# A change to a kernel

A Trainium2 kernel in raw Bass. Each change is traced through the code before it is run; then its result is given, and at the end why.

## The inputs

From the reference program:

~~~python
D_MODEL = 1024
BATCH = 1
SEQ = 1024
DEPTH = 1
N_META = 16
DN_HEAD_DIM = 128
DN_HEADS = D_MODEL // DN_HEAD_DIM
DN_KEY_DIM = DN_HEADS * DN_HEAD_DIM
DN_VAL_DIM = DN_HEADS * DN_HEAD_DIM
QKV_DIM = 2 * DN_KEY_DIM + DN_VAL_DIM
DN_CONV = 4
CHUNK = 64
LEAD_PAD = (-N_META) % CHUNK
POOL_GROUPS = 4
POOL_WINDOWS = (2, 4, 8, 16)
POOL_GROUP_DIM = D_MODEL // 8
POOL_WIDTH = POOL_GROUPS * POOL_GROUP_DIM
POOL_OUT_GROUP = D_MODEL // POOL_GROUPS
N_BRANCHES = 2
SPLIT_SIZES = (QKV_DIM, DN_VAL_DIM, DN_HEADS, DN_HEADS, POOL_WIDTH, N_BRANCHES * D_MODEL)
IN_DIM = QKV_DIM + DN_VAL_DIM + 2 * DN_HEADS + POOL_WIDTH + N_BRANCHES * D_MODEL
D_FF = 256 * ((8 * D_MODEL // 3 + 255) // 256)
FFN_CONV = 3
NORM_EPS = 1e-6
kernel_name = 'hybrid_gdn_pool_meta_block'
_drawn_inputs = setup_inputs
def setup_inputs(seed: int = 0) -> dict:
    key = jax.random.key(seed)
    ks = jax.random.split(key, 16)
    f32 = jnp.float32
    def normal(k, shape, scale):
        return jax.random.normal(k, shape, f32) * scale
    x = normal(ks[0], (BATCH, SEQ, D_MODEL), 1.0)
    meta_tokens = normal(ks[1], (N_META, D_MODEL), 1.0)
    norm_mix = 1.0 + normal(ks[2], (DEPTH, D_MODEL), 0.02)
    w_in = normal(ks[3], (DEPTH, D_MODEL, IN_DIM), D_MODEL ** -0.5)
    conv_qkv = normal(ks[4], (DEPTH, DN_CONV, QKV_DIM), DN_CONV ** -0.5)
    a_log = jnp.log(jax.random.uniform(ks[5], (DEPTH, DN_HEADS), f32, 1.0, 16.0))
    dt = jnp.exp(jax.random.uniform(ks[6], (DEPTH, DN_HEADS), f32, math.log(1e-3), math.log(1e-1)))
    dt_bias = dt + jnp.log(-jnp.expm1(-dt))
    head_norm = 1.0 + normal(ks[7], (DEPTH, DN_HEAD_DIM), 0.02)
    w_pool = normal(ks[8], (DEPTH, POOL_GROUPS, POOL_GROUP_DIM, POOL_OUT_GROUP), POOL_GROUP_DIM ** -0.5)
    pool_scale = 1.0 + normal(ks[9], (DEPTH, D_MODEL), 0.02)
    w_out = normal(ks[10], (DEPTH, D_MODEL, D_MODEL), D_MODEL ** -0.5)
    norm_ffn = 1.0 + normal(ks[11], (DEPTH, D_MODEL), 0.02)
    w_up = normal(ks[12], (DEPTH, D_MODEL, 2 * D_FF), D_MODEL ** -0.5)
    conv_ffn = normal(ks[13], (DEPTH, FFN_CONV, 2 * D_FF), FFN_CONV ** -0.5)
    w_down = normal(ks[14], (DEPTH, D_FF, D_MODEL), D_FF ** -0.5)
    norm_final = 1.0 + normal(ks[15], (D_MODEL,), 0.02)
    return {'x': x, 'meta_tokens': meta_tokens, 'norm_mix': norm_mix, 'w_in': w_in,
            'conv_qkv': conv_qkv, 'a_log': a_log, 'dt_bias': dt_bias, 'head_norm': head_norm,
            'w_pool': w_pool, 'pool_scale': pool_scale, 'w_out': w_out, 'norm_ffn': norm_ffn,
            'w_up': w_up, 'conv_ffn': conv_ffn, 'w_down': w_down, 'norm_final': norm_final}
def setup_inputs(seed=0):
    import zlib
    import numpy as np
    out = dict(_drawn_inputs(seed))
    spreads = {}
    factors = {'norm_mix': 3.842,
     'head_norm': 27.535,
     'pool_scale': 22.164,
     'norm_ffn': 15.14,
     'norm_final': 8.173}
    for name, (base, spread) in spreads.items():
        noise = np.random.default_rng([zlib.crc32(name.encode()), seed]).standard_normal(out[name].shape)
        drawn = base * np.exp(spread * noise) if base else spread * noise
        out[name] = __import__('jax').numpy.asarray(drawn.astype(out[name].dtype))
    for name, factor in factors.items():
        out[name] = (out[name] * factor).astype(out[name].dtype)
    return out
~~~

## The kernel

This version passes the check below. Parts that the changes do not touch are left out, as marked.

~~~python
from contextlib import ExitStack
import numpy as np
import concourse.bass as bass
from concourse import mybir
F32 = mybir.dt.float32
F32R = mybir.dt.float32r
ACT = mybir.ActivationFunctionType
ALU = mybir.AluOpType
AX_X = mybir.AxisListType.X
P = 128
D = 1024
SEQ = 1024
META = 16
KT = D // P
T = META + SEQ
HEADS = 8
CH = 128
# ... lines 18 to 23 left out
QKV_TILES = 3 * HEADS
# ... lines 25 to 35 left out
BLOCKS = [(0, 346), (346, 346), (692, T - 692)]
OBLOCKS = [(i * (TO // 3), TO // 3) for i in range(3)]
SUB = 16
BLKS = CH // SUB
# ... lines 40 to 46 stand in the diff
W_POOL = W_QKV + QKV_TILES
W_WPOOL = W_POOL + 4
W_ZG = W_WPOOL + 1
W_OUT = W_ZG + 3 * HEADS
# ... lines 51 to 54 left out
SLOTS = 3
# ... lines 56 to 64 left out
R_CONV, R_PSC, R_HN, R_CF = 0, 96, 104, 105
def constants():
    c = np.zeros((P, C_ALL), np.float32)
    r = np.arange(P)
# ... lines 69 to 78 stand in the diff
    return c
REC = ["P1", "V", "O", "SU", "OT"]
STEPS = ["P1", "TKN", "V", "TKB", "GROW", "KK", "TQ", "TKG", "O", "SU", "QK", "TQD", "OT"]
DOUBLING = []
for _n in range(len(LEVELS)):
    DOUBLING += [f"X{_n}", f"Y{_n}"]
STEPS += DOUBLING
LAST_Y = DOUBLING[-1]
TOP_X = DOUBLING[-2]
HALF = CH // 2
SQ = CH // 4
assert LEVELS == [SQ // 2, SQ, HALF] and SQ == 32
PREP_STEPS = [s for s in STEPS if s not in REC and s not in DOUBLING]
FORM = {"TKN": ("kn", 0), "TKB": ("kb", 1), "TQ": ("qn", 0), "TKG": ("kg", 1), "TQD": ("qd", 0)}
# ... lines 93 to 99 stand in the diff
assert [s for s in FIRST_PLAN if isinstance(s, str)] == PREP_STEPS
OUT_PLAN = [("unit", n, b) for b in range(3) for n in range(3)]
OUT_PLAN += [("unit", n, b) for n in (3, 4) for b in range(3)]
OUT_PLAN += [("unit", n, 0) for n in (5, 6, 7)]
OUT_PLAN += [("unit", 5, 1), ("back", 0), ("unit", 6, 1), ("forth", 0), ("back", 1)]
for _j, _unit in enumerate([("unit", 7, 1), ("unit", 5, 2), ("unit", 6, 2), ("unit", 7, 2), ("up", 0, 0),
# ... lines 106 to 122 left out
def hybrid_block(nc, x, meta_tokens, norm_mix, w_in, conv_qkv, a_log, dt_bias, head_norm, w_pool,
                 pool_scale, w_out, norm_ffn, w_up, conv_ffn, w_down, norm_final, consts, out):
    with ExitStack() as ctx:
        def sem(name):
            return ctx.enter_context(nc.semaphore(name))
# ... lines 128 to 143 left out
        cst = at("cst", [P, C_ALL], F32)
# ... lines 145 to 156 left out
        def plan(items, start=region):
            made, offset = [], start
            for name, shape, dt in items:
                size = 4 * int(np.prod(shape[1:]))
                made.append(at(name, shape, dt, offset))
                offset += size + (-size % 32)
            end[0] = offset
            return made
# ... lines 165 to 170 left out
            ("gtok", [P, NCH * HEADS], F32), ("gtmp", [P, 3, NCH * HEADS], F32)], end[0])
        after_gtmp = end[0]
        p_hi, p_lo, ybs = plan([
            ("p_hi", [P, 4, T], F32R), ("p_lo", [P, 4, T], F32R), ("ybs", [P, 2, TO], F32)], after_gtmp)
# ... lines 175 to 192 stand in the diff
            + [("ht", [P, KT, TO], F32)])
        yz, yg, yo = (yz0, yz1), (yg0, yg1), (yo0, yo1)
        h2, h2m = plan([("h2", [P, KT, D], F32), ("h2m", [HALO, D], F32)])
        after_h2 = end[0]
        xg, xv, cg, cv, sg = plan([
# ... lines 198 to 206 left out
        db = ctx.enter_context(nc.psum_tensor("db", [P, 4, 512], F32))
        mb = ctx.enter_context(nc.psum_tensor("mb", [P, 512], F32))
        qkv_d = nc.dram_tensor("qkv_d", [NCH * P, QKV_TILES * P], F32, kind="Internal").ap()
# ... lines 210 to 221 stand in the diff
            return f.unsqueeze(2).broadcast_to([P, n, P])
        def factor(kind, c):
            return fac[:, kind, bass.ds(c, 1), :].rearrange("p o h -> p (o h)")
        def first(n):
            return isinstance(n, int) and n == 0
        s_const = sem("s_const")
        s_zero = sem("s_zero")
# ... lines 229 to 260 left out
        s_spill = sem("s_spill")
# ... lines 262 to 273 left out
        s_ps = {n: sem(f"s_ps_{n}") for n in STEPS}
        s_ev = {n: sem(f"s_ev_{n}") for n in STEPS}
        s_bst = sem("s_bst")
        s_blk = sem("s_blk")
        s_sol = sem("s_sol")
        s_sst = sem("s_sst")
# ... lines 280 to 285 stand in the diff
        s_on = sem("s_on")
        s_ot = sem("s_ot")
        s_za = sem("s_za")
# ... lines 289 to 324 left out
        def heads(m, h):
            return m[:, h * HEADS // 2:(h + 1) * HEADS // 2, :]
        def dbank(name, h):
            return db[:, 2 * (STEPS.index(name) % 2) + h, :].rearrange("p (m c) -> p m c", m=HEADS // 2)
        def side(m):
            return slice(m % 2 * HALF, m % 2 * HALF + HALF)
        def tbank(b, n):
            return db[:, b, :].rearrange("p (k c) -> p k c", k=4)[:, :, 0:n]
        block = ctx.enter_context(nc.Block())
        @block.sync
        def _(sp):
            def load_w(n, src, i=0, per=3, wide=False):
                if n >= SLOTS:
                    sp.wait_ge(s_wlo, n - SLOTS + 1 + per * i)
                dst = w_raw[:, n % SLOTS, :]
                if not wide:
                    dst = dst.rearrange("p (k c) -> p k c", k=KT)
                sp.dma_start(dst, src).then_inc(s_w[n % SLOTS], 16)
# ... lines 343 to 345 left out
            sp.dma_start(gmix[0:META, :], norm_mix.broadcast_to([META, D])).then_inc(s_gmix, 16)
            sp.dma_start(xt[:, 1, :], x[0, 0:P, :]).then_inc(s_x[1], 16)
            sp.dma_start(gmix[META:, :], norm_mix.broadcast_to([P - META, D])).then_inc(s_gmix, 16)
            sp.dma_start(cst[:, C_ID:C_ID + P], consts[:, C_ID:C_ID + P]).then_inc(s_const, 16)
# ... lines 350 to 356 left out
            sp.dma_start(cst[:, P:], consts[:, P:]).then_inc(s_const, 16)
# ... lines 358 to 360 left out
            load_w(W_QKV + QKV_TILES - 1, cols(w_in, (QKV_TILES - 1) * P))
            for q, g in enumerate(GROUPS):
                load_w(W_POOL + q, cols(w_in, POOL_COL + g * P))
            sp.wait_ge(s_wlo, W_WPOOL - SLOTS + 1)
            sp.dma_start(w_raw[:, W_WPOOL % SLOTS, :].rearrange("p (g d) -> p g d", g=4),
                         w_pool[0].rearrange("g p d -> p g d")).then_inc(s_w[W_WPOOL % SLOTS], 16)
# ... lines 367 to 396 stand in the diff
            sp.dma_start(yl[:, :], yb_d[0:P, :]).then_inc(s_yl, 16)
            sp.wait_ge(s_form["qd"], 1)
            sp.wait_ge(s_vb, 1)
            load_tk(1)
            with sp.Fori(0, HEADS - 1) as i:
# ... lines 402 to 408 left out
                sp.dma_start(yl[:, :], yb_d[bass.ds(P + P * i, P), :]).then_inc(s_yl, 16)
# ... lines 410 to 412 left out
            def load_y(b, src, dst):
                o, w = OBLOCKS[b]
                sp.dma_start(dst[b % 2][:, :, :], src[:, o:o + w].rearrange("(k p) t -> p k t", p=P)
                             ).then_inc((s_ygin if dst is yg else s_yin)[b % 2], 16)
# ... lines 417 to 421 left out
            sp.wait_ge(s_ev["QK"], 2 * NCH)
            sp.wait_ge(s_ps["TQD"], 2 * NCH)
# ... lines 424 to 426 left out
            sp.wait_ge(s_ps[LAST_Y], 2 * (NCH - 1))
# ... lines 428 to 430 left out
            sp.wait_ge(s_ps["O"], 2 * NCH)
# ... lines 432 to 441 left out
            sp.dma_start(gffn[:, :], norm_ffn.broadcast_to([P, D])).then_inc(s_gffn, 16)
# ... lines 443 to 470 left out
        def _(pool):
            pool.memset(tiny[:, :], 0.0)
            pool.drain()
            pool.memset(eps_t, EPS).then_inc(s_zero, 1)
            pool.memset(prow[:, :, :], 0.0)
            pool.memset(ab_beta[:, :], 0.0)
            pool.memset(ab_g[:, :], 0.0).then_inc(s_zero, 1)
            pool.wait_ge(s_zero, 2)
# ... lines 479 to 481 left out
            def rows(v):
                return v.rearrange("o (i p) -> (o i) p", p=P)
            cf = conv_ffn.rearrange("o j (i p) -> (o j i) p", p=P)
            for dst, src in ((prow[0:R_PSC, 0, :], conv_qkv.rearrange("o j (i p) -> (o j i) p", p=P)),
# ... lines 486 to 488 left out
                pool.dma_start(dst, src).then_inc(s_prow, 16)
            def w_low(n, i=0, per=3):
                pool.wait_ge(s_whi, n + 1 + per * i)
                pool.tensor_tensor(w_lo[:, n % SLOTS, :], w_raw[:, n % SLOTS, :],
                                   w_hi[:, n % SLOTS, :].bitcast(F32), ALU.subtract).then_inc(s_wlo, 1)
# ... lines 494 to 497 left out
            pool.memset(pb[:, 0:16], 0.0).then_inc(s_zero, 1)
# ... lines 499 to 508 left out
            def mask(c):
                pool.tensor_tensor(nmx[:, :, :], per_head(factor(GCUM, c)),
                                   over_heads(cst[:, C_NEG:C_NEG + P]), ALU.add).then_inc(s_nm, 1)
            def state_parts(c):
                pool.tensor_tensor(kd[:, :, :], tk[:, HEADS:2 * HEADS, :], per_head(factor(FKD, c)),
# ... lines 514 to 528 stand in the diff
                    pool.tensor_tensor(out, low[:, j, j + 1:].unsqueeze(2).broadcast_to([n, rest, j + 1]),
                                       inv[:, j, 0:j + 1].unsqueeze(1).broadcast_to([n, rest, j + 1]), ALU.mult)
                    pool.drain()
                    t = pool.tensor_tensor(inv[:, j + 1:, 0:j + 1], inv[:, j + 1:, 0:j + 1], out, ALU.subtract)
                    if j < SUB - 2:
                        pool.drain()
# ... lines 535 to 548 stand in the diff
            for h in range(2):
                pool.memset(heads(st, h), 0.0).then_inc(s_ev["SU"], 1)
            with pool.Fori(0, HEADS) as i:
                pool.wait_ge(s_ev[LAST_Y], 2 * i + 2)
                mask(i + 1)
                substitute(i + 1)
                pool.wait_ge(s_ps["SU"], 2 * i + 2)
                pool.wait_ge(s_ps["OT"], 2 * i + 2)
# ... lines 557 to 570 left out
        def _(pe):
# ... lines 572 to 591 left out
            pe.wait_ge(s_const, 16)
# ... lines 593 to 635 left out
            for g in range(4):
                project(W_POOL + g, U_POOL + 3 * g)
                if g == 0:
                    turn(QKV_TILES - 1)
                    pe.wait_ge(s_const, 32)
# ... lines 641 to 652 left out
            def project_pool(q):
# ... lines 654 to 656 left out
                ws = slice(g * 2 * P + (j % 2) * P, g * 2 * P + (j % 2 + 1) * P)
                w1, w2 = (v[:, W_WPOOL % SLOTS, ws] for v in (w_hi, w_lo))
                for b, (o, w) in enumerate(OBLOCKS):
                    pe.wait_ge(s_gfree, U_WPOOL - 3 + 3 * j + b + 1)
                    u1, u2 = (v[:, g, OFF + o:OFF + o + w] for v in (p_hi, p_lo))
# ... lines 662 to 677 stand in the diff
                def product(a, b):
                    return lambda o, m: pe.matmul(o, a[:, m, :], b[:, m, :], start=True, stop=True)
                done = {n: (s_ev[n], 2 * (c - 1) if n in DOUBLING and n != LAST_Y else 2 * c) for n in STEPS}
                if name in FORM:
# ... lines 682 to 684 left out
                elif name == "GROW":
                    pe.wait_ge(s_gcp, c + 1)
                    each([], lambda o, m: pe.transpose(o, gcur[:, m:m + 1].broadcast_to([P, P]), ident))
                elif name == "KK":
                    each([done["TKN"], done["TKB"]], product(knt, kbt))
# ... lines 690 to 724 stand in the diff
                        pe.matmul(o, qdt[:, m, :], st[:, m, :], start=True, stop=False)
                        return pe.matmul(o, qkm[:, m, :], vv[:, m, :], start=False, stop=True)
                    each([done["V"], done["QK"], done["TQD"]], both)
                elif name == "SU":
# ... lines 729 to 735 left out
            pe.wait_ge(s_tm, QKV_TILES)
# ... lines 737 to 742 left out
            pe.wait_ge(s_ev["QK"], 2)
            pe.wait_ge(s_ev["TQD"], 2)
# ... lines 745 to 758 left out
            with pe.Fori(0, HEADS) as i:
                for k, name in enumerate(STEPS):
                    held = same_banks(name, STEPS[:k])
                    c = i if name in REC else i + 1
                    if not held:
                        freed = (LAST_Y, 2 * i)
                    elif held[-1] in REC:
                        freed = (held[-1], 2 * i + 2 if held[-1] == "SU" else 2 * i)
                    else:
                        freed = (held[-1], 2 * i if held[-1] in DOUBLING else 2 * i + 2)
# ... lines 769 to 861 left out
        def _(act):
# ... lines 863 to 988 left out
            for g, group in enumerate(GROUPS):
                act.wait_ge(s_g, 3 * (W_POOL + g))
                w_high(W_POOL + g + 2)
                for b, (o, w) in enumerate(BLOCKS):
# ... lines 993 to 995 left out
                    act.activation(px[:, 16 + o:16 + o + w], gb[:, b, 0:w], ACT.Copy).then_inc(s_gfree, 1)
# ... lines 997 to 1001 left out
                act.activation(p_hi[:, group, :], pool_out(group)[:, 16:], ACT.Copy).then_inc(s_phi, 1)
# ... lines 1003 to 1018 left out
            def copy_halves(name, dst, c):
                for h in range(2):
                    act.wait_ge(s_ps[name], 2 * c + h + 1)
                    act.activation(heads(dst, h), dbank(name, h), ACT.Copy).then_inc(s_ev[name], 1)
            def act_step(name, c):
# ... lines 1024 to 1027 left out
                elif name == "TQD":
                    copy_halves(name, qdt, c)
                elif name == "TKG":
                    copy_halves(name, kgt, c)
                elif name == "GROW":
# ... lines 1033 to 1038 stand in the diff
                    for h in range(2):
                        act.wait_ge(s_ps[name], 2 * c + h + 1)
                        act.activation(heads(ots, h), dbank(name, h), ACT.Square).then_inc(s_osq, 1)
                        act.activation(heads(orx, h), dbank(name, h), ACT.Copy).then_inc(s_ev[name], 1)
# ... lines 1043 to 1045 left out
                elif name == "OT":
                    copy_halves(name, ots, c)
                    act.wait_ge(s_ev[name], 2 * c + 2)
                    act.dma_start(ot_d[:, bass.ds(c * P, P)].rearrange("(h d) t -> d h t", d=P),
                                  ots[:, :, :]).then_inc(s_ot, 16)
            act.wait_ge(s_spill, 16 * QKV_TILES)
# ... lines 1052 to 1056 left out
            def gates(u, i):
                t, b = divmod(u, 3)
                o, w = OBLOCKS[b]
                if t == 0:
                    act.wait_ge(s_z, 3 * i + b + 1)
                    act.activation(zs[:, o:o + w], gb[:, b, 0:w], ACT.Sigmoid).then_inc(s_zsig, 1)
                else:
                    if t == 1:
                        act.wait_ge(s_yg, 16 * i + 16)
                    elif b == 0:
                        act.wait_ge(s_zg, i + 1)
                        act.dma_start(za_d[bass.ds(i * P, P), :], zs[:, :]).then_inc(s_za, 16)
                    act.wait_ge(s_g, U_ZG + 6 * i + 3 * (t - 1) + b + 1)
                    act.activation(gs[:, o:o + w], gb[:, b, 0:w], ACT.Sigmoid).then_inc(s_gfree, 1)
                if b == 2:
                    w_high(W_ZG + 3 + t, i)
                if u == 8:
                    act.wait_ge(s_gg, i + 1)
                    act.dma_start(yg_d[bass.ds(i * P, P), :], gs[:, :]).then_inc(s_yg, 16)
# ... lines 1076 to 1084 left out
            def y_high(b):
                o, w = OBLOCKS[b]
                for hf in range(2):
                    ks = slice(4 * hf, 4 * hf + 4)
                    act.wait_ge(s_y1, 2 * b + hf + 1)
                    act.activation(u_hi[:, ks, o:o + w], yo[b % 2][:, ks, :], ACT.Copy).then_inc(s_yhi, 1)
            def high2(j):
                n, c0 = (HALO, 0) if j == 0 else (P, HALO + (j - 1) * P)
                for h in range(2):
                    act.wait_ge(s_hnt, 2 * j + h + 1)
                    act.activation(u_hi[:, 4 * h:4 * h + 4, c0:c0 + n], tbank(2 + h, n), ACT.Copy).then_inc(s_u2hi, 1)
# ... lines 1096 to 1123 left out
            def take(j, before, i=0):
                dst = xg if j % 2 == 0 else xv
# ... lines 1126 to 1180 left out
        def _(dve):
            def drain():
                dve.drain()
# ... lines 1184 to 1192 left out
            for j in range(KT + 1):
# ... lines 1194 to 1196 left out
                for h in range(2):
                    dve.wait_ge(s_uhi, 2 * j + h + 1)
                    dst = slice(4 * h, 4 * h + 4), slice(c0, c0 + n)
# ... lines 1200 to 1237 left out
            def cumulate():
# ... lines 1239 to 1243 left out
                drain()
                dve.tensor_tensor(gtmp[:, 0, :], mb[:, 360:360 + NCH * HEADS], gflat(GCUM), ALU.subtract).then_inc(s_gsb, 1)
            def factors():
                dve.wait_ge(s_exp, 1)
                dve.reciprocal(ssq[:, 0:2 * HEADS, :], ssq[:, 0:2 * HEADS, :])
                drain()
# ... lines 1250 to 1257 left out
                drain()
                dve.tensor_tensor(fac[:, FQD], fac[:, FQ], eg, ALU.mult)
                dve.tensor_tensor(fac[:, FKG], fac[:, FKB], eg, ALU.mult).then_inc(s_fac, 1)
                drain()
            def scaled(f, n, src, kind, c):
                dve.tensor_tensor(form[:, n], tk[:, src * HEADS:(src + 1) * HEADS, :], per_head(factor(kind, c)),
                                  ALU.mult).then_inc(s_form[f], 1)
# ... lines 1265 to 1269 left out
            for q, g in enumerate(GROUPS):
# ... lines 1271 to 1273 left out
                src = px
                for k in range(g + 1):
                    dst = (pa, pb)[k % 2]
                    dve.tensor_tensor(dst[:, 16:], src[:, 16:], src[:, 16 - 2 ** k:16 + T - 2 ** k], ALU.add)
                    drain()
                    src = dst
                dst = pool_out(g)
                dve.tensor_scalar(dst[:, 16:], src[:, 16:], 1.0 / WINDOWS[g], None, ALU.mult)
                drain()
                dve.tensor_tensor(dst[:, 16:32], dst[:, 16:32], cst[:, C_INV + 16 * g:C_INV + 16 * g + 16], ALU.mult)
                drain()
                dve.tensor_tensor(dst[:, 16:], dst[:, 16:], px[:, 16:], ALU.subtract).then_inc(s_pw, 1)
                dve.wait_ge(s_phi, q + 1)
                dve.tensor_tensor(p_lo[:, g, :], dst[:, 16:], p_hi[:, g, :].bitcast(F32),
                                  ALU.subtract).then_inc(s_plo, 1)
                drain()
# ... lines 1290 to 1293 left out
                elif q == 2:
                    forms_first(0)
            def halves(name, turns, op, out_sem):
# ... lines 1297 to 1304 stand in the diff
                elif name == "TKB":
                    halves(name, c, lambda h: dve.tensor_copy(heads(kbt, h), dbank(name, h)), s_ev[name])
                elif name == "GROW":
                    dve.wait_ge(s_nm, c + 1)
                    halves(name, c, lambda h: dve.tensor_tensor(heads(ex, h), dbank(name, h), heads(nmx, h),
                                                                ALU.subtract), s_ev[name])
                elif name == "KK":
                    for h in range(2):
                        dve.wait_ge(s_dec, 2 * c + h + 1)
                        dve.wait_ge(s_ps[name], 2 * c + h + 1)
                        dve.tensor_tensor(heads(at_m, h), dbank(name, h), heads(ex, h), ALU.mult).then_inc(s_ev[name], 1)
                    scaled("qn", 0, 0, FQ, c)
                    scaled("kg", 1, 1, FKG, c)
                elif name == "TQ":
                    dve.wait_ge(s_ps[name], 2 * c + 2)
                    scaled("qd", 0, 0, FQD, c)
# ... lines 1321 to 1326 stand in the diff
                        for m in range(2):
                            t = dve.tensor_copy(heads(nmx, h)[HALF:, m::2, 0:HALF],
                                                dbank(name, h)[side(m), m::2, 0:HALF])
                        t.then_inc(s_ev[name], 1)
                elif name == LAST_Y:
                    for h in range(2):
                        dve.wait_ge(s_ps[name], 2 * (c - 1) + h + 1)
# ... lines 1334 to 1367 stand in the diff
                    halves(name, c, lambda h: dve.tensor_tensor(heads(orx, h), heads(vb, h), dbank(name, h),
                                                                ALU.subtract), s_ev[name])
                elif name == "O":
                    dve.wait_ge(s_ps[name], 2 * c + 2)
                    dve.tensor_tensor(st[:, :, :], st[:, :, :], per_head(factor(EGT, c)), ALU.mult)
                    dve.wait_ge(s_osq, 2 * c + 2)
                    dve.tensor_reduce(oss, ots[:, :, :], AX_X, ALU.add).then_inc(s_oss, 1)
                elif name == "SU":
                    drain()
# ... lines 1377 to 1380 left out
            def output_scale(c):
                dve.wait_ge(s_ort, c + 1)
                dve.reciprocal(orr, orr)
                drain()
                dve.wait_ge(s_ev["O"], 2 * c + 2)
                dve.tensor_tensor(orx[:, :, :], orx[:, :, :], per_head(orr), ALU.mult).then_inc(s_on, 1)
            for name in PREP_STEPS:
# ... lines 1388 to 1394 stand in the diff
                if t == 0:
                    dve.wait_ge(s_zsig, 3 * i + b + 1)
                    dve.scalar_tensor_tensor(zs[:, o:o + w], zs[:, o:o + w], gain(R_HN, 1), gb[:, b, 0:w],
                                             ALU.mult, ALU.mult).then_inc(s_zfree, 1)
                elif u == 5:
                    dve.wait_ge(s_gfree, U_ZG + 6 * i + 3)
                    dve.tensor_tensor(zs[:, :], zs[:, :], gs[:, :], ALU.mult).then_inc(s_zg, 1)
                elif u == 8:
                    dve.wait_ge(s_gfree, U_ZG + 6 * i + 6)
                    dve.wait_ge(s_yl, 16 * i + 16)
                    dve.tensor_tensor(gs[:, :], gs[:, :], yl[:, :], ALU.mult).then_inc(s_gg, 1)
            dve.wait_ge(s_ev["SU"], 2)
# ... lines 1407 to 1421 left out
            dve.tensor_reduce(oss, ots[:, :, :], AX_X, ALU.add).then_inc(s_oss, 1)
            output_scale(NCH - 1)
            def y_low(b):
# ... lines 1425 to 1429 left out
                drain()
                for ks in FEATURE_HALVES:
                    dve.tensor_tensor(yo[s][:, ks, :], yo[s][:, ks, :], yg[s][:, ks, :], ALU.add).then_inc(s_y1, 1)
                for hf, ks in enumerate(FEATURE_HALVES):
                    dve.wait_ge(s_yhi, 2 * b + hf + 1)
                    dve.tensor_tensor(u_lo[:, ks, o:o + w], yo[s][:, ks, :], u_hi[:, ks, o:o + w].bitcast(F32),
                                      ALU.subtract).then_inc(s_y, 1)
            for b in range(len(OBLOCKS)):
                y_low(b)
            def residual(j):
                n = HALO if j == 0 else P
                for h in range(2):
                    dst = h2m[:, h * 512:(h + 1) * 512] if j == 0 else h2[:, j - 1, h * 512:(h + 1) * 512]
                    dve.wait_ge(s_h2x[j // 3], 32 if j < 3 else 16)
                    dve.wait_ge(s_h2T, 2 * j + h + 1)
                    dve.tensor_tensor(dst, dst, db[0:n, h, :], ALU.add).then_inc(s_h2, 1)
            def scale2(j):
# ... lines 1447 to 1449 left out
                drain()
                dve.scalar_tensor_tensor(hx[0:n, j % 2, :], h2m[:, :] if j == 0 else h2[:, j - 1, :], nss[0:n, j:j + 1],
                                         gffn[0:n, :], ALU.mult, ALU.mult).then_inc(s_hx, 1)
            dve.wait_ge(s_gffn, 16)
            def low2(j):
                n, c0 = (HALO, 0) if j == 0 else (P, HALO + (j - 1) * P)
                for h in range(2):
                    dve.wait_ge(s_u2hi, 2 * j + h + 1)
                    dst = slice(4 * h, 4 * h + 4), slice(c0, c0 + n)
# ... lines 1459 to 1505 left out
            def add_down(i, u0, u1):
                for u in range(u0, u1):
                    t, half = divmod(u, 2)
                    dve.wait_ge(s_dn, 16 * i + u + 1)
                    dst = h2[:, t, half * 512:(half + 1) * 512]
# ... lines 1511 to 1562 left out
~~~

## The check

Each version is built for the chip and then run in the instruction-level simulator with its race detector on. The run must end, and the outputs must be finite and agree with the reference within bounds. A version can fail by a data race, a semaphore race, a deadlock, NaN or inf, wrong values, a read of memory that it has not written, or a refusal by the build. The simulator fills memory that was never written with NaN and refuses most reads of bytes that still belong to an earlier tile.

## Change 1, to the kernel above

~~~diff
--- before.py
+++ after.py
@@ -40,7 +40,7 @@
 LEVELS = [16, 32, 64]
 C_ID, C_CUM, C_NEG = 0, P, 2 * P
 C_LV = 3 * P
-C_INV = C_LV + len(LEVELS) * P
+C_INV = C_LV + 32
 C_ALL = C_INV + 4 * 16
 W_AB = 0
 W_QKV = 1
@@ -69,10 +69,7 @@
     c[:, C_ID:C_ID + P] = np.eye(P)
     c[:, C_CUM:C_CUM + P] = r[:, None] <= r[None, :]
     c[:, C_NEG:C_NEG + P] = np.where(r[:, None] > r[None, :], -NEG, 0.0)
-    def level(z):
-        return ((r[:, None] // z % 2 == 1) & (r[None, :] // z == r[:, None] // z - 1)).astype(np.float32)
-    for n, z in enumerate(LEVELS):
-        c[:, C_LV + n * P:C_LV + (n + 1) * P] = level(z)
+    c[:, C_LV:C_LV + SQ] = (r[:, None] // SUB % 2 == 1) & (r[None, :SQ] // SUB == 0)
     for g, w in enumerate(WINDOWS):
         c[:, C_INV + g * 16:C_INV + g * 16 + w] = np.float32(w) / np.arange(1, w + 1, dtype=np.float32)
         c[:, C_INV + g * 16 + w:C_INV + (g + 1) * 16] = 1.0
@@ -93,7 +90,7 @@
 PIECES = [(0, 3), (3, 6), (6, 8)]
 FEATURE_HALVES = slice(0, KT // 2), slice(KT // 2, KT)
 FILLS = {"P1": 2, "TKN": 0, "V": 1, "TKB": 0, "GROW": 1, "KK": 2, "TQ": 2, "TKG": 2, "O": 2, "SU": 2, "QK": 1,
-         "TQD": 1, "OT": 5, "X0": 1, "Y0": 2, "X1": 1, "Y1": 1, "X2": 0, "Y2": 1}
+         "TQD": 1, "OT": 2, "X0": 1, "Y0": 2, "X1": 2, "Y1": 2, "X2": 1, "Y2": 1}
 assert sum(FILLS.values()) == 9 * len(PIECES) and FILLS["P1"] < len(PIECES)
 FIRST_PLAN = ["TKN", ("pool", 0), "TKB", ("pool", 1), "GROW", ("pool", 2), ("pool", 3), "KK", ("pool", 4), "TQ",
               ("pool", 5), ("pool", 6), ("pool", 7), "TKG", "QK", "TQD"]
@@ -175,18 +172,20 @@
         xt, xs, gmix, prow = plan([
             ("xt", [P, 3, D], F32), ("xs", [P, 2, D], F32), ("gmix", [P, D], F32), ("prow", [P, 3, P], F32)],
             after_gtmp)
-        names = ["knt", "qnt", "kbt", "nmx", "ex", "at_m", "bd"]
+        names = ["knt", "qnt", "kbt", "nmx", "ex", "at_m"]
         live = ["qdt", "kgt", "kd", "vb", "qkm", "rr", "vv", "st", "ots"]
-        (tk, form, knt, qnt, kbt, nmx, ex, at_m, bd, blk, sol, upd, zs, gs, yl, qdt, kgt, kd, vb, qkm, rr, vv,
-         st, ots) = plan(
+        (tk, form, knt, qnt, kbt, nmx, ex, at_m, bds, rrs, tth, blk, sol, upd, zs, gs, yl, qdt, kgt, kd, vb, qkm, rr,
+         vv, st, ots) = plan(
             [("tk", [P, QKV_TILES, P], F32), ("form", [P, 2, HEADS, P], F32)]
             + [(n, [P, HEADS, P], F32) for n in names]
+            + [("bds", [P, HEADS, SQ], F32), ("rrs", [P, HEADS, SQ], F32), ("tth", [HALF, HEADS, HALF], F32)]
             + [("blk", [BLKS * HEADS, SUB * SUB], F32), ("sol", [BLKS * HEADS, SUB * SUB], F32),
                ("upd", [BLKS * HEADS, SUB * SUB // 4], F32),
                ("zs", [P, TO], F32), ("gs", [P, TO], F32), ("yl", [P, TO], F32)]
             + [(n, [P, HEADS, P], F32) for n in live])
         orx = vb
-        tt_m = kbt
+        xms = nmx[:, :, HALF:HALF + SQ]
+        tts = nmx[:, :, HALF + SQ:P]
         bw = OBLOCKS[0][1]
         yz0, yo0, yg0, yz1, yg1, yo1, ht = plan(
             [(n, [P, KT, bw], F32) for n in ("yz0", "yo0", "yg0", "yz1", "yg1", "yo1")]
@@ -210,12 +209,12 @@
         yb_d = nc.dram_tensor("yb_d", [D, TO], F32, kind="Internal").ap()
         za_d = nc.dram_tensor("za_d", [D, TO], F32, kind="Internal").ap()
         yg_d = nc.dram_tensor("yg_d", [D, TO], F32, kind="Internal").ap()
-        blk_d = nc.dram_tensor("blk_d", [BLKS * HEADS, SUB * SUB], F32, kind="Internal").ap()
-        sol_d = nc.dram_tensor("sol_d", [BLKS * HEADS, SUB * SUB], F32, kind="Internal").ap()
+        blk_d = nc.dram_tensor("blk_d", [HEADS * P, SQ], F32, kind="Internal").ap()
+        sol_d = nc.dram_tensor("sol_d", [HEADS * P, SQ], F32, kind="Internal").ap()
         ot_d = nc.dram_tensor("ot_d", [D, PAD + T], F32, kind="Internal").ap()
         ident = cst[:, C_ID:C_ID + P]
-        def lvl(n):
-            return cst[:, C_LV + n * P:C_LV + (n + 1) * P]
+        def square(p):
+            return slice(SQ * p, SQ * (p + 1))
         def over_heads(m, n=HEADS):
             return m.unsqueeze(1).broadcast_to([P, n, P])
         def per_head(f, n=HEADS):
@@ -280,6 +279,8 @@
         s_bd = sem("s_bd")
         s_rr = sem("s_rr")
         s_tt = sem("s_tt")
+        s_rd = sem("s_rd")
+        s_sz = sem("s_sz")
         s_osq = sem("s_osq")
         s_oss = sem("s_oss")
         s_ort = sem("s_ort")
@@ -367,30 +368,34 @@
             def load_tk(c):
                 sp.dma_start(tk[:, :, :].rearrange("p t d -> p (t d)"),
                              qkv_d[bass.ds(c * P, P), :]).then_inc(s_tk, 16)
-            def invert(c, n=BLKS):
-                def block(b, m):
-                    return m[SUB * b:SUB * (b + 1), :, SUB * b:SUB * (b + 1)]
-                def rows(m, b):
-                    return m[HEADS * b:HEADS * (b + 1), :].rearrange("h (r c) -> r h c", r=SUB)
-                stored = 16 * c * BLKS if n < BLKS else 16 + 16 * BLKS * (c - 1)
+            def by_rows(m):
+                return m.rearrange("(h p) c -> p h c", h=HEADS)
+            def sub_blocks(m, e):
+                return m.rearrange("(g e r) (f c) -> e f g r c", e=2, r=SUB, f=2)[e][e]
+            def sub_rows(m, e):
+                n = BLKS * HEADS // 2
+                return m[e * n:(e + 1) * n, :].rearrange("g (r c) -> g r c", r=SUB)
+            def invert(c):
                 sp.wait_ge(s_ev["KK"], 2 * c + 2)
-                for b in range(n):
-                    sp.dma_start(rows(blk_d, b), block(BLKS - n + b, at_m)).then_inc(s_bst, 16)
-                sp.wait_ge(s_bst, stored + 16 * n)
-                sp.dma_start(blk[0:HEADS * n, :], blk_d[0:HEADS * n, :]).then_inc(s_blk, 16)
+                for p in range(P // SQ):
+                    sp.dma_start(by_rows(blk_d)[square(p)], at_m[square(p), :, square(p)]).then_inc(s_bst, 16)
+                sp.wait_ge(s_bst, 16 * (P // SQ) * (c + 1))
+                for e in range(2):
+                    sp.dma_start(sub_rows(blk, e), sub_blocks(blk_d, e)).then_inc(s_blk, 16)
                 sp.wait_ge(s_sol, c + 1)
-                sp.dma_start(sol_d[0:HEADS * n, :], sol[0:HEADS * n, :]).then_inc(s_sst, 16)
-                sp.wait_ge(s_sst, 16 * c + 16)
-                if n < BLKS:
-                    sp.wait_ge(s_zero, 4)
-                for b in range(n):
-                    sp.dma_start(block(BLKS - n + b, bd), rows(sol_d, b)).then_inc(s_bd, 16)
+                for e in range(2):
+                    sp.dma_start(sub_blocks(sol_d, e), sub_rows(sol, e)).then_inc(s_sst, 16)
+                sp.wait_ge(s_sst, 32 * c + 32)
+                sp.dma_start(bds[:, :, :], by_rows(sol_d)).then_inc(s_bd, 16)
             for j, c0 in enumerate((Z_COL, GA_COL, GB_COL)):
                 load_w(W_ZG + j, cols(w_in, c0))
             sp.wait_ge(s_spill, 16 * QKV_TILES)
             sp.wait_ge(s_conv, QKV_TILES)
             load_tk(0)
-            invert(0, 1)
+            sp.wait_ge(s_zero, 4)
+            sp.dma_start(by_rows(sol_d), bds[:, :, :]).then_inc(s_sz, 16)
+            sp.wait_ge(s_sz, 16)
+            invert(0)
             sp.wait_ge(s_gfree, U_ZG)
             sp.wait_ge(s_yb[0], 16 * 4)
             sp.wait_ge(s_yb[1], 16 * 4)
@@ -514,15 +519,15 @@
                                    ALU.mult).then_inc(s_kd, 1)
                 pool.tensor_tensor(vb[:, :, :], tk[:, 2 * HEADS:, :], per_head(factor(FV, c)),
                                    ALU.mult).then_inc(s_vb, 1)
-            def substitute(c, n=BLKS):
-                n *= HEADS
+            def substitute(c):
+                n = BLKS * HEADS
                 low = blk[0:n, :].rearrange("p (r c) -> p r c", c=SUB)
                 inv = sol[0:n, :].rearrange("p (r c) -> p r c", c=SUB)
                 pool.memset(sol[0:n, :], 0.0)
                 pool.drain()
                 pool.memset(sol[0:n, ::SUB + 1], 1.0)
                 pool.drain()
-                pool.wait_ge(s_blk, 16 * c + 16)
+                pool.wait_ge(s_blk, 32 * c + 32)
                 for j in range(SUB - 1):
                     rest = SUB - 1 - j
                     out = upd[0:n, 0:rest * (j + 1)].rearrange("p (r c) -> p r c", c=j + 1)
@@ -535,14 +540,16 @@
                 t.then_inc(s_sol, 1)
             pool.wait_ge(s_plo, 4)
             mask(0)
-            pool.memset(bd[:, :, :], 0.0).then_inc(s_zero, 1)
+            pool.memset(tth[:, :, :], 0.0)
+            pool.memset(bds[:, :, :], 0.0).then_inc(s_zero, 1)
             w_low(W_ZG)
             w_low(W_ZG + 1)
-            substitute(0, 1)
+            substitute(0)
             w_low(W_ZG + 2)
             pool.wait_ge(s_gfree, U_ZG)
             pool.wait_ge(s_yb[0], 16 * 4)
             pool.wait_ge(s_yb[1], 16 * 4)
+            pool.memset(rr[:, :, :], 0.0).then_inc(s_zero, 1)
             pool.memset(gs[:, 0:1], 0.0).then_inc(s_yg, 16)
             pool.wait_ge(s_tk, 16)
             state_parts(0)
@@ -662,16 +669,30 @@
                     for m, (wt, u) in enumerate(((w1, u1), (w1, u2), (w2, u1))):
                         mm = pe.matmul(gb[:, b, 0:w], wt, u, start=(m == 0), stop=(m == 2))
                     mm.then_inc(s_g, 1)
+            def settled():
+                pe.wait_ge(s_const, 32)
             def step(name, c, freed):
                 bank = 2 * (STEPS.index(name) % 2)
-                def each(inputs, op):
+                def each(inputs, op, tiles=False):
                     for h in range(2):
+                        if tiles:
+                            settled()
                         if freed:
                             pe.wait_ge(s_ev[freed[0]], freed[1] + h + 1)
                         for s, v in inputs:
                             pe.wait_ge(s, v + h + 1)
                         for m in range(4):
                             t = op(db[:, bank + h, m * P:(m + 1) * P], 4 * h + m)
+                        t.then_inc(s_ps[name], 1)
+                def squares(inputs, op):
+                    for h in range(2):
+                        settled()
+                        if freed:
+                            pe.wait_ge(s_ev[freed[0]], freed[1] + h + 1)
+                        for s, v in inputs:
+                            pe.wait_ge(s, v + h + 1)
+                        for m in range(4 * h, 4 * h + 4):
+                            t = op(db[:, bank, m * SQ:(m + 1) * SQ], m)
                         t.then_inc(s_ps[name], 1)
                 def turned(src):
                     return lambda o, m: pe.transpose(o, src[:, m, :], ident)
@@ -690,35 +711,51 @@
                 elif name == "QK":
                     each([done["TQ"]], product(knt, qnt))
                 elif name == "X0":
-                    pe.wait_ge(s_bd, 16 + 16 * BLKS * c)
-                    each([done["KK"]], product(at_m, bd))
-                elif name == "Y0":
+                    settled()
                     pe.wait_ge(s_rr, c)
-                    each([done["X0"]], product(nmx, rr))
-                elif name == "X1":
-                    def left_squares(o, m):
-                        for z in (0, HALF):
-                            t = pe.matmul(o[z + SQ:z + HALF, 0:SQ], at_m[:, m, z + SQ:z + HALF], tt_m[:, m, z:z + SQ],
+                    def lower(o, m):
+                        for p in range(P // SQ):
+                            t = pe.matmul(o[square(p), :], at_m[square(p), m, square(p)], bds[square(p), m, :],
                                           start=True, stop=True)
                         return t
-                    each([(s_tt, 2 * (c - 1))], left_squares)
+                    squares([done["KK"]], lower)
+                elif name == "Y0":
+                    def upper(o, m):
+                        for p in range(P // SQ):
+                            t = pe.matmul(o[square(p), :], xms[square(p), m, :], rrs[square(p), m, :],
+                                          start=True, stop=True)
+                        return t
+                    squares([done["X0"]], upper)
+                elif name == "X1":
+                    settled()
+                    pe.wait_ge(s_tt, c)
+                    def left_squares(o, m):
+                        for p in (0, 2):
+                            t = pe.matmul(o[square(p + 1), :], at_m[square(p), m, square(p + 1)], tts[square(p), m, :],
+                                          start=True, stop=True)
+                        return t
+                    squares([], left_squares)
                 elif name == "Y1":
                     def right_squares(o, m):
-                        for z in (0, HALF):
-                            pe.matmul(o[z:z + SQ, 0:SQ], nmx[:, m, z:z + SQ], rr[:, m, z + SQ:z + HALF],
+                        for p in (0, 2):
+                            pe.matmul(o[square(p), :], xms[square(p + 1), m, :], rrs[square(p + 1), m, :],
                                       start=True, stop=True)
-                        return pe.matmul(o[SQ:HALF, 0:SQ], rr[:, m, SQ:HALF], nmx[:, m, 0:SQ], start=True, stop=True)
-                    each([done["X1"], done["Y0"]], right_squares)
+                        return pe.matmul(o[square(1), :], rrs[square(1), m, :], xms[square(1), m, :],
+                                         start=True, stop=True)
+                    squares([done["X1"], done["Y0"]], right_squares)
                 elif name == TOP_X:
+                    settled()
+                    pe.wait_ge(s_rd, c + 1)
                     each([done["Y1"]], lambda o, m: pe.matmul(
-                        o[side(m), 0:HALF], at_m[:, m, HALF:], tt_m[:, m, 0:HALF], start=True, stop=True))
+                        o[side(m), 0:HALF], at_m[0:HALF, m, HALF:], tth[:, m, :], start=True, stop=True), True)
                 elif name == LAST_Y:
                     each([done[TOP_X]], lambda o, m: pe.matmul(
-                        o[side(m), 0:HALF], nmx[:, m, 0:HALF], rr[:, m, HALF:], start=True, stop=True))
+                        o[side(m), 0:HALF], nmx[HALF:, m, 0:HALF], rr[HALF:, m, HALF:], start=True, stop=True), True)
                 elif name == "P1":
                     pe.wait_ge(s_ev["SU"], 2 * c + 2)
                     each([done["TKG"]], product(kgt, st))
                 elif name == "V":
+                    pe.wait_ge(s_rd, c + 1)
                     each([done["P1"], done[LAST_Y]], product(rr, orx))
                 elif name == "O":
                     def both(o, m):
@@ -1033,6 +1070,14 @@
                     for h in range(2):
                         act.wait_ge(s_ev[name], 2 * c + h + 1)
                         act.activation(heads(ex, h), heads(ex, h), ACT.Exp).then_inc(s_dec, 1)
+                elif name == "Y0":
+                    act.wait_ge(s_ps["V"], 2 * c)
+                    act.wait_ge(s_tt, c)
+                    for p in range(2):
+                        act.activation(tth[square(p), :, square(p)], tts[square(p), :, :], ACT.Copy)
+                    for p in range(P // SQ):
+                        t = act.activation(rr[square(p), :, square(p)], rrs[square(p), :, :], ACT.Copy)
+                    t.then_inc(s_rd, 1)
                 elif name == "V":
                     copy_halves(name, vv, c)
                 elif name == "O":
@@ -1297,8 +1342,8 @@
                 for h in range(2):
                     dve.wait_ge(s_ps[name], 2 * turns + h + 1)
                     op(h).then_inc(out_sem, 1)
-            def turned_squares(dst, src):
-                return dve.transpose(dst.rearrange("p m c -> p (m c)"), src.rearrange("p m c -> p (m c)"))
+            def dsquares(name):
+                return db[:, 2 * (STEPS.index(name) % 2), 0:HEADS * SQ].rearrange("p (m c) -> p m c", m=HEADS)
             def dve_step(name, c):
                 if name == "TKN":
                     dve.wait_ge(s_ps[name], 2 * c + 2)
@@ -1321,6 +1366,31 @@
                 elif name == "QK":
                     halves(name, c, lambda h: dve.tensor_tensor(heads(qkm, h), dbank(name, h), heads(ex, h),
                                                                 ALU.mult), s_ev[name])
+                elif name == "X0":
+                    dve.wait_ge(s_bd, 16 * c + 16)
+                    dve.wait_ge(s_rd, c)
+                    dve.transpose(rrs[:, :, :], bds[:, :, :]).then_inc(s_rr, 1)
+                    dve.wait_ge(s_ps[name], 2 * c)
+                    dve.tensor_tensor(xms, dsquares(name), cst[:, C_LV:C_LV + SQ].unsqueeze(1).broadcast_to(
+                        [P, HEADS, SQ]), ALU.mult).then_inc(s_ev[name], 2)
+                elif name == "Y0":
+                    dve.wait_ge(s_ps[name], 2 * c)
+                    dve.tensor_tensor(rrs[:, :, :], rrs[:, :, :], dsquares(name), ALU.subtract).then_inc(s_ev[name], 2)
+                    drain()
+                    dve.transpose(tts, rrs[:, :, :]).then_inc(s_tt, 1)
+                elif name == "X1":
+                    dve.wait_ge(s_ps[name], 2 * c)
+                    for p in (1, 3):
+                        t = dve.tensor_copy(xms[square(p), :, :], dsquares(name)[square(p), :, :])
+                    t.then_inc(s_ev[name], 2)
+                elif name == "Y1":
+                    dve.wait_ge(s_rd, c + 1)
+                    dve.wait_ge(s_ps[name], 2 * c)
+                    dve.tensor_scalar(tth[square(1), :, square(0)], dsquares(name)[square(1), :, :], -1.0, None, ALU.mult)
+                    for p in (0, 2):
+                        t = dve.tensor_scalar(rr[square(p), :, square(p + 1)], dsquares(name)[square(p), :, :], -1.0, None,
+                                              ALU.mult)
+                    t.then_inc(s_ev[name], 2)
                 elif name == TOP_X:
                     for h in range(2):
                         dve.wait_ge(s_ps[name], 2 * (c - 1) + h + 1)
@@ -1334,34 +1404,6 @@
                         for m in range(2):
                             t = dve.tensor_scalar(heads(rr, h)[0:HALF, m::2, HALF:],
                                                   dbank(name, h)[side(m), m::2, 0:HALF], -1.0, None, ALU.mult)
-                        t.then_inc(s_ev[name], 1)
-                elif name == "X0":
-                    dve.wait_ge(s_bd, 16 + 16 * BLKS * c)
-                    dve.wait_ge(s_ps["V"], 2 * c)
-                    turned_squares(rr, bd).then_inc(s_rr, 1)
-                    halves(name, c - 1, lambda h: dve.tensor_tensor(
-                        heads(nmx, h), dbank(name, h), over_heads(lvl(0), HEADS // 2), ALU.mult), s_ev[name])
-                elif name == "Y0":
-                    for h in range(2):
-                        dve.wait_ge(s_ps[name], 2 * (c - 1) + h + 1)
-                        dve.tensor_tensor(heads(rr, h), heads(rr, h), dbank(name, h), ALU.subtract).then_inc(s_ev[name], 1)
-                        drain()
-                        turned_squares(heads(tt_m, h), heads(rr, h)).then_inc(s_tt, 1)
-                elif name == "X1":
-                    for h in range(2):
-                        dve.wait_ge(s_ps[name], 2 * (c - 1) + h + 1)
-                        for z in (0, HALF):
-                            t = dve.tensor_copy(heads(nmx, h)[z + SQ:z + HALF, :, z:z + SQ],
-                                                dbank(name, h)[z + SQ:z + HALF, :, 0:SQ])
-                        t.then_inc(s_ev[name], 1)
-                elif name == "Y1":
-                    for h in range(2):
-                        dve.wait_ge(s_ps[name], 2 * (c - 1) + h + 1)
-                        dve.tensor_scalar(heads(tt_m, h)[SQ:HALF, :, 0:SQ], dbank(name, h)[SQ:HALF, :, 0:SQ], -1.0, None,
-                                          ALU.mult)
-                        for z in (0, HALF):
-                            t = dve.tensor_scalar(heads(rr, h)[z:z + SQ, :, z + SQ:z + HALF],
-                                                  dbank(name, h)[z:z + SQ, :, 0:SQ], -1.0, None, ALU.mult)
                         t.then_inc(s_ev[name], 1)
                 elif name == "P1":
                     dve.wait_ge(s_vb, c + 1)
@@ -1388,7 +1430,11 @@
                 if name != "TQD":
                     dve_step(name, 0)
             dve.wait_ge(s_bd, 16)
-            turned_squares(rr, bd).then_inc(s_ev[LAST_Y], 2)
+            dve.wait_ge(s_zero, 5)
+            for p in range(P // SQ):
+                t = dve.transpose(rr[square(p), :, square(p)], bds[square(p), :, :])
+            t.then_inc(s_ev[LAST_Y], 2)
+            dve.drain().then_inc(s_rd, 1)
             def gated(u, i):
                 t, b = divmod(u, 3)
                 o, w = OBLOCKS[b]
~~~

### Trace

1. The diff, hunk by hunk.
- Constants: three 128-wide level masks become one 32-wide mask at `C_LV`; `C_INV` is 384+32=416.
- `FILLS` shifts pieces from `OT` to the doubling steps.
- Plan: `bd` is replaced by `bds`, `rrs`, `tth`; `xms` and `tts` are views of `nmx`; `tt_m` goes.
- DRAM: `blk_d` and `sol_d` become [1024, 32]; new semaphores `s_rd`, `s_sz`.
- SP `invert`: 4 stores, 2 loads, 2 stores, 1 load; a zero fill of `sol_d`.
- Pool: full `substitute(0)`, memsets of `tth`, `bds`, `rr`.
- PE: `squares` with 32x32 tiles in one bank; `TOP_X` and `LAST_Y` with K=64; `V` waits `s_rd`.
- ACT: new step `Y0`. DVE: `X0`..`Y1` rewritten, first transposes rewritten, a drain increments `s_rd`.

2. Space. Old `bd` took 8·128·4=4096 B. New: `bds` 1024, `rrs` 1024, `tth` 8·64·4=2048, together 4096. Counted from `region`, every later offset is unchanged, and the early memset of `bds` and `tth` stays inside the bytes that the old `bd` memset covered after `s_plo` 4.

3. `FILLS` sum: P1..OT give 2+0+1+0+1+2+2+2+2+2+1+1+2=18, the doubling steps 1+2+2+2+1+1=9, total 27. Units finish at V, KK, TKG, O, QK, OT, Y0, Y1, Y2. Unit 6 ends at Y0. ACT's `gates(6)` waits `s_zg`, which DVE raises at unit 5 (OT), before its own Y0. No cycle shows in either order of gate and step.

4. Block routing. `sub_blocks` splits 1024 rows as g=32, e=2, r=16 and columns as f=2, c=16; `[e][e]` picks diagonal blocks. `sub_rows` gives partitions e·32+g, 64 in all. `by_rows(...)[square(p)]` is [32, 8, 32], equal to `at_m[square(p), :, square(p)]`. Does anything leave off-diagonal 16-blocks of `sol_d` unwritten? `by_rows(sol_d), bds` stores zeros after `s_zero` 4, and `s_sz` 16 is waited before `invert(0)`. Those bytes stay zero.

5. DMA counts. `s_bst`: 64(c+1), all four stores. `s_blk`: 32c+32, both loads, matched in `substitute`. `s_sst`: 32c+32. `s_bd`: one per chunk, 16c+16, matched in DVE X0; the first is 16. Each wait asks for the full sum. Reuse of `sol` for c+1: Pool waits `s_ev[LAST_Y]` 2i+2, behind `s_bd` of chunk i, so the store finished. `bds` reload for c+1 follows `s_ev["KK"]` of c+1, and DVE X0(c) had waited `s_ps["X0"]`, so both readers are through.

6. Chunk 0. PAD is 112 rows, and `substitute(0)` now handles all blocks instead of one. Would the padding rows spoil it? `QK` multiplies the same `ex` and transposed keys over all rows, so non-finite values would already reach the outputs. The inverse now gives those rows an identity part; the padded `vb` rows and initial `st` are zero as far as shown, so they contribute nothing. How padding rows get into `qkv_d` is left out.

7. Zero bases. Pool counts `s_zero` 4 at `bds`, 5 at `rr`. The `rr` memset follows `s_gfree` U_ZG and both `s_yb` waits, the same guard as for `st`, `kd` and `vb` around it. DVE waits `s_zero` 5 before its transposes. Can this hang? Pool reaches it after `substitute(0)`, fed by SP, and after ACT/PE pooling work; `substitute(0)` needs KK of chunk 0, already issued by DVE. The evacuation of the pooling units is left out, but the DVE loop just above contains only `dve_step(name, 0)`, so no needed DVE work is shown behind the wait.

8. Algebra. `at_m` is the transposed factor, so `at_m[sq]^T @ bds[sq]` has A10·T00 in its lower left 16-block, exactly where the mask is 1. Y0 forms X10^T·R11, subtracted from `rrs`; its transpose in `tts` is the 32x32 inverse. X1: A10·T00 into squares 1 and 3. Y1: squares 0 and 2 hold X^T·R, square 1 holds T11·X10; negated they fill `rr` upper squares and `tth[square(1), :, square(0)]`. `TOP_X` uses `at_m[0:HALF, m, HALF:]` with `tth`; `LAST_Y` uses only the upper 64 partitions of `nmx` and `rr`. All consistent.

9. Semaphore runs, c=1: `s_rr` 1, `s_tt` 1, `s_ps["X0"]` 2, `s_ev["X0"]` 2 against PE's 2(c-1)+h+1 = 1 and 2. At c=8: `s_ps` 16, `s_ev` 16 against 15 and 16. `s_rd` is 1 from the drain and c+1 after ACT Y0(c); X0 waits c, and Y1, `TOP_X` and `V` wait c+1. `s_ps["V"]` 2c is V(c-1), so ACT overwrites `rr` only after its reader.

10. Does `xms`/`tts` inside `nmx` collide? `mask(c)` writes all columns, and DVE GROW reads them before X0. `TOP_X` results go to columns 0:64; `xms` is 64:96, `tts` 96:128. The next mask waits `s_ev[LAST_Y]`, behind `TOP_X`, behind `s_rd` c+1, so ACT's reading of `tts` is over. `rrs` rewriting waits `s_rd` c, and PE Y1(c-1) was already waited by DVE.

11. PSUM. Odd steps use bank 2, even ones bank 0. DVE waits both halves (2c) before reading a bank, so PE is not writing then. X0 waits TQD half 1 too, which keeps bank 3 safe for X2; Y0 waits OT half 1 likewise for bank 1 and Y2. Row tiles: within X0/Y0 tile p writes quadrant p only; X1 maps 0→1, 2→3; Y1 maps 1→0, 3→2, 1→1. No quadrant gets two row tiles in one step, as the Trainium skill's PSUM page demands, and between steps a DVE event stands. Start partitions 0/32/64/96 are the ones the TensorE page allows.

12. DVE hazards. Y0's subtract feeds its transpose through a `drain()`. X0's `rrs` returns in Y0 only after `s_ps["Y0"]`. Y0 has one PSUM input only.

13. Operand form. The removed code flattened transposes to two dims; `dve.transpose(tts, rrs[:, :, :])` passes three, with a strided output. Each innermost run is 32, one block. The Trainium skill gives 32x32 blocks but does not say whether the builder takes three dims. That is an open build risk, not a finding.

14. ACT's loop is left out; if it did not call `act_step("Y0", c)`, `s_rd` would stall. Nothing printed shows that.

15. No fault was found. The riskiest new access is ACT's write of the `rr` diagonal squares while earlier `V` readers and later `V` readers exist; `act.wait_ge(s_ps["V"], 2 * c)` and `pe.wait_ge(s_rd, c + 1)` close it. Remaining doubt lies in the three-dim transpose and the unseen ACT loop. The forecast is that the version will pass.

Verdict before the run: it passes the check (chance of passing: 77 in 100).

### Result

The version passed the check. It also gave the right result on a Trainium2 chip.

## Why change 1 passed

A near version failed with a data race:

~~~text
RaceCondition: Single-core race (core 0)
WRITE(rr_101) without proper synchronization with prior op READ(p_lo_73) which is PE instruction #2409, but this WRITE is only synchronized with PE instructions through #2399.
Prior Instruction I-1871 :  PE Matmult out=[dt.float32@gb_set:[[1536, 128], [1, 342]]] in=[dt.float32r@p_lo_73_set+3134:[[4160, 128], [1, 342]], dt.float32r@w_hi_52_set+2816:[[3072, 128], [1, 128]]] start_tensor_calc=False stop_tensor_calc=False tile_size=(128, 128) tile_position=(0, 0) 
Current Instruction I-520 :  PL Memset out=[dt.float32@rr_101_set:[[1024, 128], [1, 1024]]] mode=Const constant=0 
~~~

From that version to this one:

~~~diff
--- before.py
+++ after.py
@@ -540,9 +540,7 @@
                 t.then_inc(s_sol, 1)
             pool.wait_ge(s_plo, 4)
-            pool.wait_ge(s_spill, 16 * QKV_TILES)
+            mask(0)
+            pool.memset(tth[:, :, :], 0.0)
             pool.memset(bds[:, :, :], 0.0).then_inc(s_zero, 1)
-            mask(0)
-            pool.memset(rr[:, :, :], 0.0)
-            pool.memset(tth[:, :, :], 0.0).then_inc(s_zero, 1)
             w_low(W_ZG)
             w_low(W_ZG + 1)
@@ -552,4 +550,5 @@
             pool.wait_ge(s_yb[0], 16 * 4)
             pool.wait_ge(s_yb[1], 16 * 4)
+            pool.memset(rr[:, :, :], 0.0).then_inc(s_zero, 1)
             pool.memset(gs[:, 0:1], 0.0).then_inc(s_yg, 16)
             pool.wait_ge(s_tk, 16)
~~~

The easiest place to break was Pool's new clear of `rr`. `p_hi` and `p_lo` are planned from `after_gtmp`, while `rr` belongs to a plan that starts at the default `region`. The near version's message shows that the two ranges share bytes: its WRITE to `rr_101` meets a READ of `p_lo_73`.

That version cleared `rr` soon after `pool.wait_ge(s_plo, 4)`. Four `s_plo` increments say that DVE has written `p_lo`. They do not say that PE has read it in `project_pool`. The named matmul fits group 3: 3134 = 3·1040 + 14 in `p_lo`. Pool was ordered with PE only through #2399, and the read is #2409.

Here `pool.memset(rr[:, :, :], 0.0).then_inc(s_zero, 1)` stands after `pool.wait_ge(s_gfree, U_ZG)` and the two `s_yb` waits. `s_gfree` counts evacuations of PE results, so the wait likely covers every pooling projection; the value of `U_ZG` is left out. The clears of `bds` and `tth` stay early, inside the 4096 bytes per partition of the old `bd`, counted from `region`.

The late clear still comes before the next write of `rr`: DVE waits `s_zero` 5 before it transposes squares into `rr`. The deciding rule, that a write must be ordered after earlier reads of the same bytes, comes from the message.

The trace in hindsight. The forecast was right. Step 7 decided it: it placed the `rr` clear behind `s_gfree` and both `s_yb` waits and followed `s_zero` to 5. It justified the guard by the neighbours `st`, `kd` and `vb` and did not name `p_lo`, the buffer being protected. Step 15 ranked ACT's write of `rr` as riskiest; the near run points to the Pool clear.

Step 11 uses the measured bank × quadrant collision. The PSUM page also quotes a stricter whole-bank rule for different row tiles, which the step passes over; this version did give the right result on a chip.

The result settles the doubts of steps 13 (three-dim transpose) and 14 (unseen ACT loop). Step 6, on zero padded `vb` rows, and step 7, on `U_ZG`, rested on left-out lines.

To carry over. When a change adds an early clear of a buffer planned over another phase's operands, check that the wait before it covers the last reader of those bytes, since a semaphore raised by their writer (here `s_plo`) does not, unless the writer had waited for that reader before raising it.
